# A change to a kernel

A Trainium2 kernel in Tile. Each change is traced through the code before it is run; then its result is given, and at the end why.

## The inputs

From the reference program:

~~~python
D_MODEL = 1024
BATCH = 1
SEQ = 512
DEPTH = 1
SSD_INNER = D_MODEL
SSD_HEAD_DIM = 64
SSD_HEADS = SSD_INNER // SSD_HEAD_DIM
SSD_GROUPS = 4
SSD_STATE = 128
SSD_CHUNK = 128
SSD_CONV = 4
SSD_BC = SSD_GROUPS * SSD_STATE
SSD_CONV_CH = SSD_INNER + 2 * SSD_BC
DT_MIN = 0.001
DT_MAX = 0.1
ATT_HEAD_DIM = 64
ATT_HEADS = D_MODEL // 128
ATT_INNER = ATT_HEADS * ATT_HEAD_DIM
Q_BLOCK = 128
N_GROUPS = 4
EXPERTS_PER_GROUP = 4
N_EXPERTS = N_GROUPS * EXPERTS_PER_GROUP
TOP_K = 2
EXPERT_FF = D_MODEL // 2
IN_SIZES = (SSD_INNER, SSD_CONV_CH, SSD_HEADS, ATT_INNER, ATT_INNER, ATT_INNER, ATT_HEADS, D_MODEL, D_MODEL)
N_IN = sum(IN_SIZES)
N_MOD = 6
DEEPNORM_ALPHA = (2 * DEPTH) ** 0.25
DEEPNORM_BETA = (8 * DEPTH) ** -0.25
LN_EPS = 1e-5
kernel_name = 'hybrid_ssd_fox_hmoe_deepnorm_adaln'
~~~

The reference program's inputs, by name, type and shape:

~~~text
x: float32 [1, 512, 1024]
c: float32 [1, 1024]
w_mod: float32 [1, 1024, 6144]
b_mod: float32 [1, 6144]
w_in: float32 [1, 1024, 6680]
conv_w: float32 [1, 4, 2048]
conv_b: float32 [1, 2048]
dt_bias: float32 [1, 16]
a_log: float32 [1, 16]
d_skip: float32 [1, 16]
ssd_norm_w: float32 [1, 1024]
forget_b: float32 [1, 8]
w_ssd_o: float32 [1, 1024, 1024]
w_att_o: float32 [1, 512, 1024]
w_o: float32 [1, 1024, 1024]
ln1_g: float32 [1, 1024]
ln1_b: float32 [1, 1024]
w_router_group: float32 [1, 1024, 4]
b_router_group: float32 [1, 4]
w_router_expert: float32 [1, 1024, 16]
b_router_expert: float32 [1, 16]
w_gate: float32 [1, 16, 1024, 512]
w_up: float32 [1, 16, 1024, 512]
w_down: float32 [1, 16, 512, 1024]
ln2_g: float32 [1, 1024]
ln2_b: float32 [1, 1024]
~~~

## The kernel

This version passes the check below. Parts that the changes do not touch are left out, as marked.

~~~python
from contextlib import ExitStack, contextmanager
import concourse.bass as bass
import concourse.tile as tile
from concourse import mybir
from concourse.bass import ds
from concourse.masks import make_identity
from concourse._compat import with_exitstack
F32 = mybir.dt.float32
F32R = mybir.dt.float32r
BF16 = mybir.dt.bfloat16
I32 = mybir.dt.int32
AF = mybir.ActivationFunctionType
ALU = mybir.AluOpType
AX = mybir.AxisListType
P = 128
S = 512
D = 1024
NT = S // P
KT = D // P
FF = 512
NE = 16
ALPHA = 2.0 ** 0.25
EPS = 1e-5
NEG = -1.0e30
BIG = 32768.0
UNIT = 512
EVAC = 400
LA, SA = 1, 2
W3 = 4
XS = 3
S0, S1 = 5, 6
AHEAD = [6] * 13
class Chunk:
    def __init__(self, mem, tl, u0, n):
        self.mem, self.tl, self.u0, self.n = mem, tl, u0, n
        self.ap = mem.tiles[tl][:, u0 * UNIT:(u0 + n) * UNIT]
    def v(self, *dims):
        n = 1
        for d in dims:
            n *= d
        a = self.ap[:, :n]
        if len(dims) == 1:
            return a
        if len(dims) == 2:
            return a.rearrange("p (a b) -> p a b", b=dims[1])
        return a.rearrange("p (a b c) -> p a b c", b=dims[1], c=dims[2])
    def free(self):
        self.mem.free(self)
class Mem:
    def __init__(self, pool, name, n_units, dtype, per_tile=4):
        self.tiles, self.state, self.clock, self.name, self.kept, self.packed = [], [], 0, name, 0, False
        while n_units > 0:
            n = min(per_tile, n_units)
            self.tiles.append(pool.tile([P, n * UNIT], dtype, name=f"{name}{len(self.tiles)}"))
            self.state.append([0] * n)
            n_units -= n
    def room(self, n, reserve=0):
        if sum(x is not None for st in self.state for x in st) < n + reserve:
            return False
        return any(None not in st[u:u + n] for st in self.state for u in range(0, len(st) - n + 1, n))
    def alloc(self, n):
        best = None
        for t, st in enumerate(self.state):
            for u in range(0, len(st) - n + 1, n):
                run = st[u:u + n]
                if None in run:
                    continue
                key = (n < 4 and t < self.kept, self.packed and None not in st, max(run), t, u)
                if best is None or key < best:
                    best = key
        if best is None:
            raise RuntimeError(f"{self.name}: no room for {n} units: {self.state}")
        t, u = best[-2:]
        for i in range(u, u + n):
            self.state[t][i] = None
        return Chunk(self, t, u, n)
    def free(self, ch):
        self.clock += 1
        for i in range(ch.u0, ch.u0 + ch.n):
            assert self.state[ch.tl][i] is None
            self.state[ch.tl][i] = self.clock
class Banks:
    def __init__(self, tiles):
        self.tiles, self.i = tiles, 0
    def get(self):
        self.i += 1
        return self.tiles[(self.i - 1) % len(self.tiles)]
@with_exitstack
def hybrid_layer(ctx: ExitStack, tc: tile.TileContext, A, out, dump=None):
    nc = tc.nc
    def dbg(name, ap):
        if dump is not None and name in dump:
            nc.sync.dma_start(dump[name], ap)
    cp = ctx.enter_context(tc.tile_pool(name="cp", bufs=1))
    psp = ctx.enter_context(tc.tile_pool(name="psp", bufs=1, space=bass.MemoryType.PSUM))
    banks = [psp.tile([P, 512], F32, name=f"bank{i}") for i in range(8)]
    mm = Banks(banks[0:3])
    tr = Banks(banks[3:5])
    sc = Banks(banks[5:8])
    FM = Mem(cp, "fm", 46, F32)
    RM = Mem(cp, "rm", 48, F32R)
    FM.kept = 4
# ... lines 103 to 106 left out
    def row_bcast(src, n, off=0):
        return bass.AP(tensor=src.tensor, offset=src.offset + off, ap=[[0, P], [1, n]])
    xts = []
    for i in range(NT):
        c_ = FM.alloc(2)
        nc.sync.dma_start(c_.v(D), x2[i * P:(i + 1) * P, :])
        xts.append(c_)
    rwc = FM.alloc(1)
    rw = rwc.ap[0:112, 0:P]
# ... lines 116 to 120 left out
    ident = cp.tile([P, P], F32, name="ident")
    make_identity(nc, ident)
    itf = cp.tile([P, P], F32, name="itf")
    nc.gpsimd.iota(itf, pattern=[[1, P]], base=0, channel_multiplier=0, allow_small_or_imprecise_dtypes=True)
    pcol = cp.tile([P, 1], F32, name="pcol")
    nc.gpsimd.iota(pcol, pattern=[[1, 1]], base=0, channel_multiplier=1, allow_small_or_imprecise_dtypes=True)
    tri = cp.tile([P, P], F32, name="tri")
    nc.vector.tensor_scalar(tri, itf, pcol, None, op0=ALU.is_ge)
    negm = cp.tile([P, P], F32, name="negm")
    nc.vector.tensor_scalar(negm, itf, pcol, NEG, op0=ALU.is_gt, op1=ALU.mult)
    ones = cp.tile([P, P], F32, name="ones")
    nc.vector.memset(ones, 1.0)
    epsc = cp.tile([P, 1], F32, name="epsc")
    nc.vector.memset(epsc, EPS)
    bias24 = cp.tile([P, 24], F32, name="bias24")
    nc.sync.dma_start(bias24[:, 0:16], row_bcast(A["dt_bias"], 16))
    nc.sync.dma_start(bias24[:, 16:24], row_bcast(A["forget_b"], 8))
    nega = cp.tile([P, 16], F32, name="nega")
    nc.sync.dma_start(nega, row_bcast(A["a_log"], 16))
    dsk = cp.tile([P, 8], F32, name="dsk")
# ... lines 141 to 148 left out
    nc.sync.dma_start(wdf[:, :, 16:24], w_in_k[:, :, 4624:4632])
    colp = tr.get()
    nc.tensor.transpose(colp[:, 0:112], rw, ident[0:112, 0:112])
    cols = cp.tile([P, 112], F32, name="cols")
# ... lines 153 to 155 left out
    ctan = cp.tile([P, KT], F32, name="ctan")
    nc.scalar.activation(ctan, cols[:, 0:8], AF.Tanh, scale=0.5)
    cact = cp.tile([P, KT], F32, name="cact")
    nc.vector.scalar_tensor_tensor(cact, ctan, 1.0, cols[:, 0:8], op0=ALU.add, op1=ALU.mult)
    nc.vector.tensor_scalar(cact, cact, 0.5, None, op0=ALU.mult)
    def ln_stats(src, name):
        st = cp.tile([P, 2, 6], F32, name=f"st_{name}")
        mv = cp.tile([P, 4], F32, name=f"mv_{name}")
        for hf in range(2):
            nc.vector.bn_stats(st[:, hf, :], src[:, hf * 512:(hf + 1) * 512])
        nc.vector.bn_aggr(mv[:, 0:2], st)
        nc.scalar.activation(mv[:, 2:3], mv[:, 1:2], AF.Sqrt, bias=epsc)
        nc.vector.reciprocal(mv[:, 2:3], mv[:, 2:3])
        return mv
# ... lines 170 to 174 left out
    def split(hi, lo, src):
        nc.scalar.copy(hi, src)
        nc.vector.tensor_tensor(lo, src, hi.bitcast(F32), op=ALU.subtract)
    class Stream:
        def __init__(self):
            self.raws, self.parts, self.raw_of = [], [], {}
            self.nload = self.nsplit = self.ntake = 0
            self.load_ahead, self.split_ahead = 3, 2
        def add(self, units, loads, parts):
            for n, part in enumerate(parts):
                self.parts.append((len(self.raws), n == len(parts) - 1) + part)
            self.raws.append((units, loads))
        def load(self, upto, must):
            while self.nload < len(self.raws) and self.nload <= upto:
                units, loads = self.raws[self.nload]
                if self.nload > must and not FM.room(units):
                    return
                raw = FM.alloc(units)
                loads(raw)
                self.raw_of[self.nload] = raw
                self.nload += 1
        def pump(self):
            pos = self.ntake
            while True:
                if self.nsplit < len(self.parts):
                    at = self.parts[self.nsplit][0]
                    self.load(at + self.load_ahead, at if self.nsplit <= pos else -1)
                if self.nsplit >= len(self.parts) or self.nsplit > pos + self.split_ahead:
                    return
                r, last, units, view, shape = self.parts[self.nsplit]
                if r >= self.nload or (self.nsplit > pos and not RM.room(2 * units)):
                    return
                hi = RM.alloc(units)
                if self.nsplit > pos and not RM.room(units):
                    hi.free()
                    return
                lo = RM.alloc(units)
                hv, lv = hi.v(*shape), lo.v(*shape)
                split(hv, lv, view(self.raw_of[r]))
                if last:
                    self.raw_of.pop(r).free()
                self.parts[self.nsplit] = (r, hi, lo, hv, lv)
                self.nsplit += 1
        def take(self):
            self.pump()
            self.ntake += 1
            r = self.parts[self.ntake - 1][1:]
            self.parts[self.ntake - 1] = (self.parts[self.ntake - 1][0],)
            return r
    ws = Stream()
    def add_cols(w, offs, k_tiles=KT):
        wk = w.rearrange("(k p) n -> p k n", p=P)
        n = len(offs)
        def loads(raw):
            r = raw.v(k_tiles, n * P)
            j = 0
            while j < n:
                m = 1
                while j + m < n and offs[j + m] == offs[j] + m * P:
                    m += 1
                nc.sync.dma_start(r[:, :, j * P:(j + m) * P], wk[:, :, offs[j]:offs[j] + m * P])
                j += m
        def view(j):
            return lambda raw: raw.v(k_tiles, n * P)[:, :, j * P:(j + 1) * P]
        u = k_tiles * P // UNIT
        ws.add(u * n, loads, [(u, view(j), (k_tiles, P)) for j in range(n)])
    def rows_of(w, k0, nk):
        return w.rearrange("(k p) n -> p k n", p=P)[:, k0:k0 + nk, :]
    def add_rows(w, k0, nk, n):
        def loads(raw):
            nc.sync.dma_start(raw.v(nk, n), rows_of(w, k0, nk))
        def view(t):
            return lambda raw: raw.v(2, D)[:, t, :]
        ws.add(4, loads, [(2, view(t), (D,)) for t in range(2)])
# ... lines 249 to 262 left out
    for k0 in range(0, KT, 2):
        add_rows(A["w_o"][0], k0, 2, D)
    wg_all, wu_all, wd_all = A["w_gate"][0], A["w_up"][0], A["w_down"][0]
    class Experts:
        def __init__(self, experts, raws, parts):
            self.src = []
            for wg_, wu_, wd_ in experts:
                for w in (wg_, wu_):
                    self.src += [(rows_of(w, k0, 4), 4, FF) for k0 in (0, 4)]
                self.src += [(rows_of(wd_, k0, 2), 2, D) for k0 in (0, 2)]
            self.raws, self.parts = raws, parts
            self.state = (0, 0, 0, 0)
        @property
        def state(self):
            return self.nload, self.nsplit, self.ntake, self.ndrop
        @state.setter
        def state(self, st):
            self.nload, self.nsplit, self.ntake, self.ndrop = st
        def load(self):
            while self.nload < len(self.src) and self.nload - self.nsplit // 2 < len(self.raws):
                src, nk, n = self.src[self.nload]
                nc.sync.dma_start(self.raws[self.nload % len(self.raws)].v(nk, n), src)
                self.nload += 1
        def pump(self, ahead):
            self.load()
            while self.nsplit < min(self.ntake + ahead, 2 * len(self.src), self.ndrop + len(self.parts),
                                    2 * self.nload):
                n = self.nsplit
                hi, lo = self.parts[n % len(self.parts)]
                split(hi, lo, self.raws[n // 2 % len(self.raws)].v(2, D)[:, n % 2, :])
                self.nsplit += 1
                self.load()
        def take(self, ahead):
            self.pump(1 + ahead)
            self.ntake += 1
            assert self.nsplit >= self.ntake, (self.state, len(self.raws), len(self.parts))
            return self.parts[(self.ntake - 1) % len(self.parts)]
        def drop(self):
            self.ndrop += 1
    ew = Experts([(wg_all[e], wu_all[e], wd_all[e]) for e in range(NE)], [], [])
    w_mod_k = w_mod.rearrange("(k p) n -> p k n", p=P)
    modc = cp.tile([P, 16], F32, name="modc")
    def mod_chunk(c0s, accs):
        raws = []
        for c0 in c0s:
            raws.append(FM.alloc(4))
            nc.sync.dma_start(raws[-1].v(KT, 256), w_mod_k[:, :, c0:c0 + 256])
        for k in range(KT):
            for raw, acc in zip(raws, accs):
                r = raw.v(KT, 256)[:, k, :]
                if k == 0:
                    nc.vector.tensor_scalar(acc, r, cact[:, 0:1], None, op0=ALU.mult)
                else:
                    nc.vector.scalar_tensor_tensor(acc, r, cact[:, k:k + 1], acc, op0=ALU.mult, op1=ALU.add)
        for raw in raws:
            raw.free()
    def mm3(pt, whi, wlo, act, nk, ks=None):
        for k in ks if ks is not None else range(nk):
            ah, al = act[k]
            nc.tensor.matmul(pt, whi[:, k, :], ah.ap, start=(k == 0), stop=False)
            nc.tensor.matmul(pt, whi[:, k, :], al.ap, start=False, stop=False)
            nc.tensor.matmul(pt, wlo[:, k, :], ah.ap, start=False, stop=(k == nk - 1))
    acc6 = banks[0:3] + banks[5:8]
    hT = []
    for j in range(4):
        accs = [FM.alloc(1), FM.alloc(1)]
        mod_chunk([D + j * 256, j * 256], [a.v(256) for a in accs])
        for sc_, acc in zip((1, 0), accs):
            pt = tr.get()
            for t in range(2):
                nc.tensor.matmul(pt[:, t:t + 1], acc.v(256)[:, t * P:(t + 1) * P], ones[:, 0:1], start=True, stop=True)
            o = 8 * sc_ + 2 * j
            nc.vector.scalar_tensor_tensor(modc[:, o:o + 2], pt[:, 0:2], float(sc_), cols[:, 8 + o:10 + o],
                                           op0=ALU.add, op1=ALU.add)
            acc.free()
        ws.load(j, -1)
        for k in (2 * j, 2 * j + 1):
            pt = tr.get()
            for i in range(NT):
                nc.tensor.transpose(pt[:, i * P:(i + 1) * P], xts[i].v(D)[:, k * P:(k + 1) * P], ident)
            hi, lo, full = RM.alloc(1), RM.alloc(1), FM.alloc(1)
            nc.scalar.activation(hi.ap, pt, AF.Identity, bias=modc[:, k:k + 1], scale=modc[:, 8 + k:9 + k])
            nc.scalar.activation(full.ap, pt, AF.Identity, bias=modc[:, k:k + 1], scale=modc[:, 8 + k:9 + k])
            nc.vector.tensor_tensor(lo.ap, full.ap, hi.ap.bitcast(F32), op=ALU.subtract)
            dbg(f"hT{k}", full.ap)
            full.free()
            hT.append((hi, lo))
        if j == 0:
            ws.load_ahead, ws.split_ahead = 0, 1
# ... lines 352 to 357 left out
    for c_ in xts:
        c_.free()
    def proj(act, nk):
        hi, lo, hv, lv = ws.take()
        pt = mm.get()
        mm3(pt, hv, lv, act, nk)
        hi.free()
        lo.free()
        return pt
    hp = ExitStack()
    hp.enter_context(tc.high_priority(100000))
    wdr = cp.tile([P, KT, 48], F32R, name="wdr")
# ... lines 370 to 372 left out
    i2 = cp.tile([48, 24], F32, name="i2")
# ... lines 374 to 386 left out
    for nm in ("pre", "npre", "u", "s", "s2", "pl", "sp", "a24", "tot", "dtoe"):
        sm[nm] = cp.tile([P, NT, 24], F32, name=f"sm_{nm}")
# ... lines 389 to 413 left out
    r64 = cp.tile([P, NT, 64], F32, name="r64")
    nc.vector.memset(r64, 0.0)
    nc.vector.tensor_copy(r64[:, :, 0:24], cs)
    fo = cp.tile([P, 8], F32, name="fo")
# ... lines 418 to 437 left out
    self32 = cp.tile([64, 32], F32, name="self32")
    nc.vector.tensor_tensor(self32, ident[0:64, 0:32], ident[0:64, 32:64], op=ALU.add)
    selT = cp.tile([64, 24], F32R, name="selT")
# ... lines 441 to 465 left out
    for hi, lo, _, _ in first:
        hi.free()
        lo.free()
    def proj_in():
        return ready.pop(0) if ready else proj(hT, KT)
    for g in range(4):
# ... lines 472 to 534 left out
        for t in range(2):
            j = 2 * g + t
            Ms = []
            for hh in range(2):
# ... lines 539 to 541 left out
                M = FM.alloc(1)
# ... lines 543 to 550 left out
            E = FM.alloc(1)
# ... lines 552 to 590 left out
    for j in range(8):
        nc.vector.scalar_tensor_tensor(gun[j].ap, gun[j].ap, cols[:, 104 + j:105 + j], ssq.ap,
                                       op0=ALU.mult, op1=ALU.mult)
        hi, lo = RM.alloc(1), RM.alloc(1)
        nc.scalar.copy(hi.ap, gun[j].ap)
        nc.vector.tensor_tensor(lo.ap, gun[j].ap, hi.ap.bitcast(F32), op=ALU.subtract)
        dbg(f"g{j}", gun[j].ap)
        gun[j].free()
        gT.append((hi, lo))
    ssq.free()
    oF = []
    for j in range(4):
# ... lines 603 to 605 left out
        nc.scalar.copy(vv.ap, proj(hT, KT))
        pt = tr.get()
        for c in range(NT):
            nc.tensor.transpose(pt[:, c * P:(c + 1) * P], vv.ap[:, c * P:(c + 1) * P], ident)
# ... lines 610 to 613 left out
        mxs = cp.tile([P, 2, NT, 2], F32, name=f"mxs{j}")
        for hh in range(2):
            h = 2 * j + hh
            hs = slice(hh * 64, (hh + 1) * 64)
            pf = sc.get()
            nc.tensor.matmul(pf, selT[:, 16 + h:17 + h].to_broadcast([64, P]), rowsR, start=True, stop=True)
            nf, nfm = FM.alloc(1), FM.alloc(1)
            nc.scalar.mul(nf.ap, pf, -1.0)
            nc.vector.tensor_tensor(nfm.v(NT, P), nf.v(NT, P), negm[:, None, :].to_broadcast([P, NT, P]), op=ALU.add)
            for i in range(NT):
                w = (i + 1) * P
                ps = sc.get()
                if ps is po:
                    ps = sc.get()
                nc.tensor.matmul(ps[:, 0:w], q.ap[hs, i * P:(i + 1) * P], kk.ap[hs, 0:w], start=True, stop=True)
                L = FM.alloc(1)
                fq = fcs[:, i, h:h + 1]
# ... lines 631 to 636 left out
                sm_ = mxs[:, hh, i, 1:2]
                nc.vector.tensor_reduce(mx, L.ap[:, 0:w], axis=AX.X, op=ALU.max, negate=True)
                nc.scalar.activation(L.ap[:, 0:w], L.ap[:, 0:w], AF.Exp, bias=mx, accum_out=sm_)
                nc.vector.reciprocal(sm_, sm_)
                nc.vector.tensor_scalar(L.ap[:, 0:w], L.ap[:, 0:w], sm_, None, op0=ALU.mult)
                pp = tr.get()
                for c in range(i + 1):
                    nc.tensor.transpose(pp[:, c * P:(c + 1) * P], L.ap[:, c * P:(c + 1) * P], ident)
                L.free()
                PT = FM.alloc(1)
# ... lines 647 to 657 left out
        nc.scalar.copy(o.ap, po)
        dbg(f"o{j}", o.ap)
        oF.append(o)
        for t in (q, kk, vt):
            t.free()
    rowsC.free()
    wr = cp.tile([P, KT, 20], F32, name="wr")
    nc.sync.dma_start(wr[:, :, 0:4], A["w_router_group"][0].rearrange("(k p) n -> p k n", p=P))
    nc.sync.dma_start(wr[:, :, 4:20], A["w_router_expert"][0].rearrange("(k p) n -> p k n", p=P))
    br = cp.tile([P, 20], F32, name="br")
# ... lines 668 to 670 left out
    def mod_row(idx, plus, row, col=None):
        def piece(j):
# ... lines 673 to 675 left out
            bt = cp.tile([1, 256], F32, name=f"bt{idx}_{j}", tag="bt", bufs=2)
            nc.sync.dma_start(bt, b_mod[0:1, idx * D + j * 256:idx * D + (j + 1) * 256])
            nc.vector.tensor_tensor(a[0:1], a[0:1], bt, op=ALU.add)
            pt = tr.get()
            nc.tensor.matmul(pt[:, 0:256], ones, a, start=True, stop=True)
            if col is not None:
                for t in range(2):
                    nc.tensor.matmul(pt[:, 256 + t:257 + t], a[:, t * P:(t + 1) * P], ones[:, 0:1],
                                     start=True, stop=True)
                nc.vector.tensor_scalar(col[:, 2 * j:2 * j + 2], pt[:, 256:258], plus, None, op0=ALU.add)
            nc.vector.tensor_scalar(row[:, j * 256:(j + 1) * 256], pt[:, 0:256], plus, None, op0=ALU.add)
            acc.free()
        todo.extend((lambda j=j: piece(j)) for j in range(4))
    gt1c, gt2c, sc2c, sh2c = (FM.alloc(2) for _ in range(4))
    gt1, gt2, sc2, sh2 = (c_.v(D) for c_ in (gt1c, gt2c, sc2c, sh2c))
    col2 = cp.tile([P, 2, KT], F32, name="col2")
    mod_row(2, 1.0, gt1)
# ... lines 693 to 695 left out
    def some():
        if todo:
            todo.pop(0)()
    ys = []
    for j in range(8):
        pt = proj(gT, KT)
        y = FM.alloc(1)
        nc.scalar.mul(y.ap, pt, 0.5)
        ys.append(y)
        some()
    for hi, lo in gT:
# ... lines 707 to 709 left out
    for j in range(4):
        hi, lo = RM.alloc(1), RM.alloc(1)
        nc.scalar.copy(hi.ap, oF[j].ap)
        nc.vector.tensor_tensor(lo.ap, oF[j].ap, hi.ap.bitcast(F32), op=ALU.subtract)
        oF[j].free()
        oT.append((hi, lo))
    ya = []
    for j in range(8):
        pt = proj(oT, 4)
        y = FM.alloc(1)
        nc.scalar.mul(y.ap, pt, 0.5)
        ya.append(y)
        some()
    for hi, lo in oT:
        hi.free()
        lo.free()
    mg = []
    for j in range(8):
        for y in (ys[j], ya[j]):
# ... lines 729 to 733 left out
        nc.vector.tensor_tensor(ys[j].ap, ys[j].ap, ya[j].ap, op=ALU.add)
        hi, lo = RM.alloc(1), RM.alloc(1)
        nc.scalar.copy(hi.ap, ys[j].ap)
        nc.vector.tensor_tensor(lo.ap, ys[j].ap, hi.ap.bitcast(F32), op=ALU.subtract)
        dbg(f"m{j}", ys[j].ap)
        ys[j].free()
        ya[j].free()
        mg.append((hi, lo))
    for hi, lo in hT:
        hi.free()
        lo.free()
    rtc = [FM.alloc(4), 0]
    def rtile(nm, shape, dt=F32):
        if dt is not F32:
            return cp.tile(shape, dt, name=f"rt_{nm}")
        n = 1
        for d in shape[1:]:
            n *= d
        a = rtc[0].ap[:, rtc[1]:rtc[1] + n]
        rtc[1] += -(-n // 2) * 2
        assert rtc[1] <= 4 * UNIT
        for ax_ in range(len(shape) - 1, 1, -1):
            a = a.rearrange("p (a b) -> p a b", b=shape[ax_]) if ax_ == len(shape) - 1 else \
                a.rearrange("p (a b) c -> p a b c", b=shape[ax_])
        return a
# ... lines 759 to 772 left out
    nc.vector.memset(bigb[:, 0:1], BIG / P)
    while todo:
        some()
    ln1c = FM.alloc(4)
    ln1g, ln1b = (ln1c.v(2, D)[:, t, :] for t in range(2))
    nc.sync.dma_start(ln1g, row_bcast(A["ln1_g"], D))
    nc.sync.dma_start(ln1b, row_bcast(A["ln1_b"], D))
    wo = [ws.take() for _ in range(KT)]
    xrc = [FM.alloc(4) for _ in range(2)]
    xrs = [c_.v(2, D)[:, t, :] for c_ in xrc for t in range(2)]
    for i in range(NT):
        nc.sync.dma_start(xrs[i], x2[i * P:(i + 1) * P, :])
    for _ in range(W3):
        ew.raws.append(FM.alloc(4))
    ew.load()
    lg = rtile("lg", [P, NT, 20])
    gm, m1c, m2c, tmx = (rtile(n, [P, NT]) for n in ("gm", "m1c", "m2c", "tmx"))
    tg, pen = rtile("tg", [P, NT, 4]), rtile("pen", [P, NT, 4])
    t16, em, oh1, oh2, rk = (rtile(n, [P, NT, 16]) for n in ("t16", "em", "oh1", "oh2", "rk"))
    selb = rtile("selb", [P, NT, 16], BF16)
    mm2 = Banks([banks[0], banks[1], banks[2], banks[5]])
    blg, brk = banks[6], banks[7]
    def first_max(mx, src, t, tm, dst=None):
        nc.vector.tensor_reduce(mx, src, axis=AX.X, op=ALU.max)
        nc.vector.scalar_tensor_tensor(t, src, mx, rev[:, 0:t.shape[-1]], op0=ALU.is_equal, op1=ALU.mult)
        nc.vector.tensor_reduce(tm, t, axis=AX.X, op=ALU.max)
        if dst is not None:
            nc.vector.tensor_scalar(dst, t, tm, None, op0=ALU.is_equal)
    def route(i):
        nc.vector.tensor_tensor(lg[:, i, :], blg[:, i * 20:(i + 1) * 20], br, op=ALU.add)
        tm = tmx[:, i:i + 1]
        first_max(gm[:, i:i + 1], lg[:, i, 0:4], tg[:, i, :], tm)
        nc.vector.tensor_scalar(pen[:, i, :], tg[:, i, :], tm, NEG, op0=ALU.not_equal, op1=ALU.mult)
        nc.vector.tensor_tensor(em[:, i, :].rearrange("p (g e) -> p g e", e=4),
                                lg[:, i, 4:20].rearrange("p (g e) -> p g e", e=4),
                                pen[:, i, :].unsqueeze(2).to_broadcast([P, 4, 4]), op=ALU.add)
        first_max(m1c[:, i:i + 1], em[:, i, :], t16[:, i, :], tm, oh1[:, i, :])
        nc.vector.scalar_tensor_tensor(em[:, i, :], oh1[:, i, :], 2.0 * NEG, em[:, i, :], op0=ALU.mult, op1=ALU.add)
        first_max(m2c[:, i:i + 1], em[:, i, :], t16[:, i, :], tm)
        nc.vector.scalar_tensor_tensor(selb[:, i, :], t16[:, i, :], tm, oh1[:, i, :], op0=ALU.is_equal, op1=ALU.add)
    def ranks(i):
        pr = brk[:, i * 16:(i + 1) * 16]
        for c in range(i):
            nc.tensor.matmul(pr, onesb, selb[:, c, :], start=(c == 0), stop=False)
        nc.tensor.matmul(pr, trisb, selb[:, i, :], start=(i == 0), stop=True)
        return nc.vector.scalar_tensor_tensor(rk[:, i, :], pr, 1.0, selb[:, i, :], op0=ALU.add, op1=ALU.mult)
    @contextmanager
    def in_order(engines):
        traced = nc.cur_bb.bb.instructions
        n, prev = len(traced), {}
        yield
        for ins in traced[n:]:
            if ins.engine in engines:
                if ins.engine in prev:
                    tc.add_manual_dep(ins, prev[ins.engine], mybir.DependencyInfo(
                        mybir.DependencyClass.NoSync, mybir.DependencyReason.DATA), reason="in_order")
                prev[ins.engine] = ins.name
    h2s, h2Ts, wps = [None] * NT, [None] * NT, [None] * NT
    def w_o(i):
        wps[i] = [mm2.get(), mm2.get()]
        tsl = slice(i * P, (i + 1) * P)
        for halves in ((0,), (1,)) if i == NT - 1 else ((0, 1),):
            for k in range(KT):
                mh, ml = mg[k]
                wh, wl = wo[k][0:2]
                for sta, mov in ((mh, wh), (mh, wl), (ml, wh)):
                    for hf in halves:
                        nc.tensor.matmul(wps[i][hf], sta.ap[:, tsl], mov.ap[:, hf * 512:(hf + 1) * 512],
                                         start=(k == 0 and sta is mh and mov is wh),
                                         stop=(k == KT - 1 and sta is ml))
    def norms(i):
        r, mv = xrs[i], cp.tile([P, 8], F32, name=f"mv_{i}")
        h2s[i], h2Ts[i] = FM.alloc(2), FM.alloc(2)
        h2, junk = h2s[i].v(D), h2Ts[i].v(D)
        for hf in range(2):
            hs = slice(hf * 512, (hf + 1) * 512)
            nc.vector.tensor_tensor(h2[:, hs], wps[i][hf], gt1[:, hs], op=ALU.mult)
        nc.vector.scalar_tensor_tensor(r, r, ALPHA, h2, op0=ALU.mult, op1=ALU.add, accum_out=mv[:, 0:1])
        for n, (dst, gain, bias, acc) in enumerate(((r, ln1g, ln1b, mv[:, 4:5]), (h2, sc2, sh2, None))):
            m_, v_ = mv[:, 4 * n + 1:4 * n + 2], mv[:, 4 * n + 2:4 * n + 3]
            nc.vector.tensor_scalar(m_, mv[:, 4 * n:4 * n + 1], -1.0 / D, None, op0=ALU.mult)
            nc.scalar.activation(junk, r, AF.Square, bias=m_, accum_out=v_)
            nc.scalar.activation(v_, v_, AF.Sqrt, bias=epsc, scale=1.0 / D)
            if dst is r:
                nc.vector.scalar_tensor_tensor(h2, r, m_, gain, op0=ALU.add, op1=ALU.mult)
            else:
                nc.vector.scalar_tensor_tensor(h2, r, m_, gain, op0=ALU.add, op1=ALU.mult)
            nc.vector.reciprocal(v_, v_)
            if acc is not None:
                nc.vector.scalar_tensor_tensor(dst, h2, v_, bias, op0=ALU.mult, op1=ALU.add, accum_out=acc)
            else:
                nc.vector.scalar_tensor_tensor(dst, h2, v_, bias, op0=ALU.mult, op1=ALU.add)
        nc.sync.dma_start(h2d[i * P:(i + 1) * P, :], h2)
    def logits(i):
        h2T, h2 = h2Ts[i].v(D), h2s[i].v(D)
        for hf in range(2):
            pt = tr.get()
            for k in range(4):
                nc.tensor.transpose(pt[:, k * P:(k + 1) * P], h2[:, (4 * hf + k) * P:(4 * hf + k + 1) * P], ident)
            nc.scalar.copy(h2T[:, hf * 512:(hf + 1) * 512], pt)
        h2s[i].free()
        for k in range(KT):
            nc.tensor.matmul(blg[:, i * 20:(i + 1) * 20], h2T[:, k * P:(k + 1) * P], wr[:, k, :],
                             start=(k == 0), stop=(k == KT - 1))
        h2Ts[i].free()
        keep_x1(i)
    def keep_x1(i):
        r = xrs[i]
        nc.scalar.mul(r, r, ALPHA)
        nc.sync.dma_start(moed[i * P:(i + 1) * P, :], r)
    def last(i, between):
        r = xrs[i]
        h2a, h2b = h2s[i] = FM.alloc(2), FM.alloc(2)
        h2Ts[i] = FM.alloc(2)
        t, h2, h2T = h2a.v(D), h2b.v(D), h2Ts[i].v(D)
        halves = [slice(hf * 512, (hf + 1) * 512) for hf in range(2)]
        st = cp.tile([P, 2, 6], F32, name="st_l")
        mv = cp.tile([P, 4], F32, name="mv_l")
        def stat():
            nc.vector.bn_aggr(mv[:, 0:2], st)
            nc.scalar.activation(mv[:, 2:3], mv[:, 1:2], AF.Sqrt, bias=epsc)
            nc.vector.reciprocal(mv[:, 2:3], mv[:, 2:3])
        for hf, hs in enumerate(halves):
            nc.vector.tensor_tensor(t[:, hs], wps[i][hf], gt1[:, hs], op=ALU.mult)
            nc.vector.scalar_tensor_tensor(r[:, hs], r[:, hs], ALPHA, t[:, hs], op0=ALU.mult, op1=ALU.add)
            nc.vector.bn_stats(st[:, hf, :], r[:, hs])
        stat()
        for hf, hs in enumerate(halves):
            nc.vector.scalar_tensor_tensor(r[:, hs], r[:, hs], mv[:, 0:1], ln1g[:, hs], op0=ALU.subtract, op1=ALU.mult)
            nc.vector.scalar_tensor_tensor(r[:, hs], r[:, hs], mv[:, 2:3], ln1b[:, hs], op0=ALU.mult, op1=ALU.add)
            nc.vector.bn_stats(st[:, hf, :], r[:, hs])
        stat()
        nc.vector.scalar_tensor_tensor(mv[:, 3:4], mv[:, 0:1], -1.0, mv[:, 2:3], op0=ALU.mult, op1=ALU.mult)
        for hf, hs in enumerate(halves):
            nc.scalar.activation(t[:, hs], r[:, hs], AF.Identity, bias=mv[:, 3:4], scale=mv[:, 2:3])
        for hf, hs in enumerate(halves):
            nc.vector.tensor_tensor(h2[:, hs], t[:, hs], sc2[:, hs], op=ALU.mult)
            nc.vector.tensor_tensor(h2[:, hs], h2[:, hs], sh2[:, hs], op=ALU.add)
        nc.sync.dma_start(h2d[i * P:(i + 1) * P, :], h2)
        for hf in range(2):
            pt = tr.get()
            for k in range(4 * hf, 4 * hf + 4):
                nc.tensor.transpose(pt[:, k % 4 * P:(k % 4 + 1) * P], t[:, k * P:(k + 1) * P], ident)
            for k in range(4 * hf, 4 * hf + 4):
                nc.scalar.activation(h2T[:, k * P:(k + 1) * P], pt[:, k % 4 * P:(k % 4 + 1) * P], AF.Identity,
                                     bias=col2[:, 1, k:k + 1], scale=col2[:, 0, k:k + 1])
        between()
        for k in range(KT):
            nc.tensor.matmul(blg[:, i * 20:(i + 1) * 20], h2T[:, k * P:(k + 1) * P], wr[:, k, :],
                             start=(k == 0), stop=(k == KT - 1))
        keep_x1(i)
        for c_ in (h2a, h2b, h2Ts[i]):
            c_.free()
    ET = mybir.EngineType
    def between():
        route(2)
        for i in range(3):
            ranks(i)
    with in_order((ET.PE, ET.DVE, ET.Activation)):
        w_o(0)
        w_o(1)
        norms(0)
        logits(0)
        norms(1)
        w_o(2)
        route(0)
        logits(1)
        ew.raws.append(xrc[0])
        ew.load()
        norms(2)
        w_o(3)
        route(1)
        logits(2)
        last(3, between)
        ew.raws.append(ln1c)
        ew.raws.append(xrc[1])
        ew.load()
        route(3)
        ranks(3)
    for hi, lo in mg:
        hi.free()
        lo.free()
    for t in wo:
        t[0].free()
        t[1].free()
    for c_ in (gt1c, sc2c, sh2c):
        c_.free()
    dbg("lg", lg)
    bg, bua, bub, by0, by1 = banks[0], banks[1], banks[2], banks[5], banks[6]
    tr = Banks([banks[3], banks[4]])
    bix = banks[7]
    RM.packed = True
    xTb = [(RM.alloc(2), RM.alloc(2)) for _ in range(2)]
    hTb = [(RM.alloc(1), RM.alloc(1)) for _ in range(2)]
    while RM.room(4):
        c_ = RM.alloc(4)
        ew.parts.append((c_.ap[:, 0:D], c_.ap[:, D:2 * D]))
    FM.packed = True
    xgb = [FM.alloc(2) for _ in range(2)]
    for c_ in xgb:
        nc.gpsimd.memset(c_.v(D), 0.0)
    yob = [FM.alloc(2) for _ in range(3)]
    sgs = [FM.alloc(1) for _ in range(2)]
    while FM.room(4):
        ew.raws.append(FM.alloc(4))
    ohb = rtile("ohb", [P, 2, NT, P], BF16)
    ohx = rtile("ohx", [P, NT, P], BF16)
    rkx = rtile("rkx", [P, NT])
    ixs = [rtile(f"ix{t}", [P, 1], I32) for t in range(5)]
    gws = [rtile(f"gw{t}", [P, 1]) for t in range(5)]
    def onehots(oh, ranks):
        for c in range(NT):
            nc.vector.tensor_scalar(oh[:, c, :], itb, ranks[:, c:c + 1], None, op0=ALU.is_equal)
    def tokens(t, oh, xg, au, n0=0, n1=5):
        pi = bix[:, 64 + n0:64 + n1]
        nc.tensor.matmul(pi, onesb, bigb[:, n0:n1], start=True, stop=False)
        for c in range(NT):
            nc.tensor.matmul(pi, oh[:, c, :], au(c)[:, n0:n1], start=False, stop=(c == NT - 1))
        if n0 == 0:
            nc.vector.tensor_scalar(ixs[t], bix[:, 64:65], bix[:, 65:66], None, op0=ALU.add)
            nc.gpsimd.indirect_dma_start(out=xg.v(D), out_offset=None, in_=h2d[:, :],
                                         in_offset=bass.IndirectOffsetOnAxis(ap=ixs[t][:, 0:1], axis=0),
                                         bounds_check=S - 1, oob_is_err=False)
        if n1 == 5:
            nc.vector.tensor_reduce(gws[t], bix[:, 66:69], axis=AX.X, op=ALU.add)
    def base_tokens(e, n0=0, n1=5):
        tokens(e % 4, ohb[:, e % 2], xgb[e % 2], lambda c: aux[:, c, e, :], n0, n1)
    def x_split(xg, dst):
        hi, lo = dst
        for hf in range(2):
            pt = tr.get()
            for k in range(4):
                nc.tensor.transpose(pt[:, k * P:(k + 1) * P], xg.v(D)[:, (4 * hf + k) * P:(4 * hf + k + 1) * P], ident)
            sl = slice(hf * 512, (hf + 1) * 512)
            nc.scalar.copy(hi.v(D)[:, sl], pt)
            nc.vector.tensor_tensor(lo.v(D)[:, sl], pt, hi.v(D)[:, sl].bitcast(F32), op=ALU.subtract)
    def gates_of_all():
        ge = rtile("ge", [P, NT, 4])
        nc.vector.tensor_tensor(ge, lg[:, :, 0:4], gm.unsqueeze(2).to_broadcast([P, NT, 4]), op=ALU.subtract)
        nc.scalar.activation(ge, ge, AF.Exp)
        gp, ew, p1, p2 = (rtile(n, [P, NT]) for n in ("gp", "ew", "p1", "p2"))
        nc.vector.tensor_tensor(ew, m2c, m1c, op=ALU.subtract)
        nc.scalar.activation(ew, ew, AF.Exp)
        nc.vector.tensor_tensor(oh2, selb, oh1, op=ALU.subtract)
        nc.vector.tensor_reduce(gp, ge, axis=AX.X, op=ALU.add)
        nc.vector.scalar_tensor_tensor(p1, ew, 1.0, gp, op0=ALU.add, op1=ALU.mult)
        nc.vector.reciprocal(p1, p1)
        nc.vector.tensor_tensor(p2, p1, ew, op=ALU.mult)
        nc.vector.tensor_tensor(oh1, oh1, p1.unsqueeze(2).to_broadcast([P, NT, 16]), op=ALU.mult)
        nc.vector.tensor_tensor(oh2, oh2, p2.unsqueeze(2).to_broadcast([P, NT, 16]), op=ALU.mult)
        gates = rtile("gates", [P, NT, 16])
        nc.vector.tensor_tensor(gates, oh1, oh2, op=ALU.add)
        dbg("gates", gates)
        for t in range(3):
            nc.vector.tensor_copy(aux[:, :, :, 2 + t], gates)
            if t < 2:
                nc.vector.tensor_tensor(gates, gates, aux[:, :, :, 2 + t], op=ALU.subtract)
        base_tokens(0, 2, 5)
    MAXO = 4
    cnt = rtile("cnt", [P, 16])
    cnti = rtile("cnti", [P, 17], I32)
    ext = rtile("ext", [P, 2, 16])
    nov = rtile("nov", [P, 1])
    def counts():
        pc = bix[:, 72:88]
        for c in range(NT):
            nc.tensor.matmul(pc, onesb, selb[:, c, :], start=(c == 0), stop=(c == NT - 1))
        nc.vector.tensor_copy(cnt, pc)
        nc.vector.tensor_copy(cnti[:, 0:16], cnt)
        for b in range(2):
            nc.vector.tensor_scalar(ext[:, b, :], cnt, float((b + 2) * P) + 0.5, None, op0=ALU.is_gt)
        nc.vector.tensor_reduce(nov, ext, axis=AX.XY, op=ALU.add)
        nc.vector.tensor_copy(cnti[:, 16:17], nov)
        dbg("cnt", cnt)
    with in_order((ET.DVE, ET.Activation)):
        onehots(ohb[:, 0], rk[:, :, 0])
        base_tokens(0, 0, 2)
        counts()
        onehots(ohb[:, 1], rk[:, :, 1])
        gates_of_all()
        ew.pump(S0)
        x_split(xgb[0], xTb[0])
        ew.pump(S1)
        base_tokens(1)
        onehots(ohb[:, 0], rk[:, :, 2])
    class Ffn:
        def __init__(self, xT, hT_, sg, yo, ys_):
            self.xh, self.xl = xT[0].v(KT, P), xT[1].v(KT, P)
            self.hh, self.hl = hT_
            self.sg, self.yo, self.ys = sg, yo, ys_
        def pair(self, outs, k, wh, wl, first, last, sh, sl):
            for n, (sta, mov) in enumerate(((sh, wh), (sh, wl), (sl, wh))):
                for pt, cs_ in outs:
                    nc.tensor.matmul(pt, sta[:, k, :], mov[:, cs_], start=(first and n == 0), stop=(last and n == 2))
        def up(self, bank, kp, part, cs_):
            hv, lv = (p_.rearrange("p (a b) -> p a b", b=FF) for p_ in part)
            for t in range(2):
                k = 2 * kp + t
                self.pair([(bank, cs_)], k, hv[:, t, :], lv[:, t, :], k == 0, k == 7, self.xh, self.xl)
        def silu(self, bank):
            nc.scalar.activation(self.sg.ap, bank, AF.Silu)
        def hid(self, pu, pt):
            sg = self.sg
            for half in range(2):
                cs_ = slice(half * 256, half * 256 + 256)
                ins = nc.vector.tensor_tensor(sg.ap[:, cs_], sg.ap[:, cs_], pu[:, cs_], op=ALU.mult)
                for t in (2 * half, 2 * half + 1):
                    nc.tensor.transpose(pt[:, t * P:(t + 1) * P], sg.ap[:, t * P:(t + 1) * P], ident)
                nc.scalar.copy(self.hh.ap[:, cs_], pt[:, cs_])
                nc.vector.tensor_tensor(self.hl.ap[:, cs_], pt[:, cs_], self.hh.ap[:, cs_].bitcast(F32),
                                        op=ALU.subtract)
            return ins
        def down(self, kf, part):
            self.pair([(self.ys[0], slice(0, 512)), (self.ys[1], slice(512, 1024))], kf, part[0], part[1],
                      kf == 0, kf == 3, self.hh.v(4, P), self.hl.v(4, P))
        def add(self, t):
            yo = self.yo
            for hf, b in enumerate(self.ys):
                hs = slice(hf * 512, (hf + 1) * 512)
                nc.vector.scalar_tensor_tensor(yo.v(D)[:, hs], b, gws[t], gt2[:, hs], op0=ALU.mult, op1=ALU.mult)
            nc.gpsimd.indirect_dma_start(out=moed[:, :], out_offset=bass.IndirectOffsetOnAxis(ap=ixs[t][:, 0:1], axis=0),
                                         in_=yo.v(D), in_offset=None, bounds_check=S - 1, oob_is_err=False,
                                         compute_op=ALU.add)
    def expert(e, strm, more=False, before=None):
        o = 1 - e % 2
        f = Ffn(xTb[e % 2], hTb[e % 2], sgs[e % 2], yob[e % 2], (by0, by1))
        fx = Ffn(xTb[o], hTb[o], sgs[o], yob[2], (bg, bua))
        if strm is ew and e + 2 < NE:
            base_tokens(e + 2)
        if more:
            nc.vector.tensor_scalar(rkx, rk[:, :, e], float(P), None, op0=ALU.subtract)
            onehots(ohx, rkx)
            tokens(4, ohx, yob[2], lambda c: aux[:, c, e, :])
        if before is not None:
            before()
        kept = []
        def part(n, run):
            p_ = strm.take(AHEAD[n])
            run(p_)
            if more and n < 8:
                kept.append(p_)
            else:
                strm.drop()
        for kp in range(4):
            part(kp, lambda p_: f.up(bg, kp, p_, slice(0, 512)))
        f.silu(bg)
        for kp in range(4):
            part(4 + kp, lambda p_: f.up(bua, kp, p_, slice(0, 512)))
            if more and kp == XS:
                x_split(yob[2], xTb[o])
        ins = f.hid(bua, bub)
        with tc.issue_after(ins.ins):
            if more:
                for kp in range(8):
                    fx.up((by0, by1)[kp // 4], kp % 4, kept[kp], slice(0, 512))
                    strm.drop()
                    strm.pump(AHEAD[8])
                    if kp == 3:
                        fx.silu(by0)
                fx.hid(by1, bub)
            if strm is ew and e + 1 < NE:
                x_split(xgb[o], xTb[o])
                if e + 3 < NE:
                    onehots(ohb[:, o], rk[:, :, e + 3])
            def downs(kf, p_):
                f.down(kf, p_)
                if more:
                    fx.down(kf, p_)
            for kf in range(4):
                part(8 + kf, lambda p_: downs(kf, p_))
            if more:
                fx.add(4)
            strm.pump(AHEAD[12])
        return f
    n_toks = [nc.values_load(cnti[0:1, e:e + 1], min_val=0, max_val=S) for e in range(NE)]
    finish = None
    for e in range(NE):
        at = ew.state, tr.i
        with tc.If(n_toks[e] <= P) as cmp:
            f = expert(e, ew, before=finish)
        after = ew.state
        ew.state, tr.i = at
        with cmp.Else():
            expert(e, ew, True, finish)
        assert after == ew.state
        finish = lambda f=f, e=e: f.add(e % 4)
    r_ = [c_.v(2, D) for c_ in ew.raws[-3:]]
    ln2g, ln2b, ms, junk = r_[0][:, 0, :], r_[0][:, 1, :], [q_[:, t, :] for q_ in r_[1:] for t in range(2)], yob[0].v(D)
    nc.sync.dma_start(ln2g, row_bcast(A["ln2_g"], D))
    nc.sync.dma_start(ln2b, row_bcast(A["ln2_b"], D))
# ... lines 1163 to 1189 left out
    def over(t):
# ... lines 1191 to 1193 left out
        strm = Experts([[w[ds(e_reg, 1)].rearrange("e k n -> (e k) n") for w in (wg_all, wu_all, wd_all)]],
                       ew.raws[:-3], ew.parts)
        strm.pump(AHEAD[12])
        nc.vector.tensor_tensor(rkt, rk, ohe[:, t:t + 1, :].to_broadcast([P, NT, 16]), op=ALU.mult)
        nc.vector.tensor_reduce(rkx, rkt, axis=AX.X, op=ALU.add)
        nc.vector.tensor_scalar(rkx, rkx, ob[:, t:t + 1], None, op0=ALU.subtract)
# ... lines 1200 to 1203 left out
        nc.vector.tensor_copy(auxc, auxf)
        onehots(ohx, rkx)
        tokens(t % 2, ohx, xgb[t % 2], lambda c: auxc[:, c, :])
        x_split(xgb[t % 2], xTb[t % 2])
        expert(t, strm).add(t % 2)
    with ExitStack() as nest:
        for t in range(MAXO):
            nest.enter_context(tc.If(n_over > t))
# ... lines 1212 to 1214 left out
    for i in range(NT):
        m = ms[i]
        if i % 2:
            mv = cp.tile([P, 4], F32, name=f"mv_c{i}")
# ... lines 1219 to 1231 left out
_INS = ['x', 'c', 'w_mod', 'b_mod', 'w_in', 'conv_w', 'conv_b', 'dt_bias', 'a_log', 'd_skip', 'ssd_norm_w',
        'forget_b', 'w_ssd_o', 'w_att_o', 'w_o', 'ln1_g', 'ln1_b', 'w_router_group', 'b_router_group',
        'w_router_expert', 'b_router_expert', 'w_gate', 'w_up', 'w_down', 'ln2_g', 'ln2_b']
def kernel(**inputs):
# ... lines 1236 to 1242 left out
    for name in _INS:
        a = _np.ascontiguousarray(inputs[name])
        arrays[f"in_{name}"] = a
        args[name] = nc.dram_tensor(f"in_{name}", a.shape, _mybir.dt.from_np(a.dtype), kind="ExternalInput").ap()
    out = nc.dram_tensor("out_0", (1, S, D), F32, kind="ExternalOutput").ap()
    with _tile.TileContext(nc) as tc:
        hybrid_layer(tc, args, out)
    r = _run(nc, [arrays], core_ids=[0])
    return r.results[0]["out_0"]
~~~

## The check

Each version is built for the chip and then run in the instruction-level simulator with its race detector on. The run must end, and the outputs must be finite and agree with the reference within bounds. A version can fail by a data race, a semaphore race, a deadlock, NaN or inf, wrong values, a read of memory that it has not written, or a refusal by the build. The simulator fills memory that was never written with NaN and refuses most reads of bytes that still belong to an earlier tile. Tile gives a tile its slot at its first write; tiles of one tag take their slots in the order in which the code first writes them, while other ready work may be reordered; a deadlock over slots is found when the kernel is built. The race detector takes semaphore waits and drains, with what follows from them, as order. Queue order serves between TensorE's matmuls and transposes, except in the row-tile case below; on another engine it does not order a compute instruction's write after an earlier compute instruction's read, whatever the distance. It also counts as data races, when nothing orders them, two engines on one PSUM bank and 32-partition quadrant, reads included; two matmuls from different row tiles of one tiling mode into one bank and quadrant; and two Pool instructions in which different Q7 cores both read or both write the same 16 partitions, the cores being counted from each operand's start partition. A wait on an engine's compute instruction covers its earlier compute instructions. Most reads of SBUF or PSUM bytes last written under another tensor's name are refused, padding included.

## Change 1, to the kernel above

~~~diff
--- before.py
+++ after.py
@@ -28,7 +28,7 @@
 LA, SA = 1, 2
 W3 = 4
 XS = 3
-S0, S1 = 5, 6
+S0, S1, S2 = 2, 4, 6
 AHEAD = [6] * 13
 class Chunk:
     def __init__(self, mem, tl, u0, n):
@@ -916,65 +916,41 @@
             for k in range(4 * hf, 4 * hf + 4):
                 nc.scalar.activation(h2T[:, k * P:(k + 1) * P], pt[:, k % 4 * P:(k % 4 + 1) * P], AF.Identity,
                                      bias=col2[:, 1, k:k + 1], scale=col2[:, 0, k:k + 1])
-        between()
         for k in range(KT):
             nc.tensor.matmul(blg[:, i * 20:(i + 1) * 20], h2T[:, k * P:(k + 1) * P], wr[:, k, :],
                              start=(k == 0), stop=(k == KT - 1))
+        between()
         keep_x1(i)
         for c_ in (h2a, h2b, h2Ts[i]):
             c_.free()
     ET = mybir.EngineType
-    def between():
-        route(2)
-        for i in range(3):
-            ranks(i)
-    with in_order((ET.PE, ET.DVE, ET.Activation)):
-        w_o(0)
-        w_o(1)
-        norms(0)
-        logits(0)
-        norms(1)
-        w_o(2)
-        route(0)
-        logits(1)
-        ew.raws.append(xrc[0])
-        ew.load()
-        norms(2)
-        w_o(3)
-        route(1)
-        logits(2)
-        last(3, between)
+    bg, bua, bub, by0, by1 = banks[0], banks[1], banks[2], banks[5], banks[6]
+    bix = banks[7]
+    xTb, hTb, xgb, yob, sgs = [], [], [], [], []
+    def setup_experts():
+        for hi, lo in mg:
+            hi.free()
+            lo.free()
+        for t in wo:
+            t[0].free()
+            t[1].free()
+        for c_ in (gt1c, sc2c, sh2c):
+            c_.free()
+        RM.packed = FM.packed = True
+        for _ in range(2):
+            xTb.append((RM.alloc(2), RM.alloc(2)))
+            hTb.append((RM.alloc(1), RM.alloc(1)))
+        while RM.room(4):
+            c_ = RM.alloc(4)
+            ew.parts.append((c_.ap[:, 0:D], c_.ap[:, D:2 * D]))
+        xgb.extend(FM.alloc(2) for _ in range(2))
+        for c_ in xgb:
+            nc.gpsimd.memset(c_.v(D), 0.0)
+        yob.extend(FM.alloc(2) for _ in range(3))
+        sgs.extend(FM.alloc(1) for _ in range(2))
         ew.raws.append(ln1c)
         ew.raws.append(xrc[1])
         ew.load()
-        route(3)
-        ranks(3)
-    for hi, lo in mg:
-        hi.free()
-        lo.free()
-    for t in wo:
-        t[0].free()
-        t[1].free()
-    for c_ in (gt1c, sc2c, sh2c):
-        c_.free()
-    dbg("lg", lg)
-    bg, bua, bub, by0, by1 = banks[0], banks[1], banks[2], banks[5], banks[6]
-    tr = Banks([banks[3], banks[4]])
-    bix = banks[7]
-    RM.packed = True
-    xTb = [(RM.alloc(2), RM.alloc(2)) for _ in range(2)]
-    hTb = [(RM.alloc(1), RM.alloc(1)) for _ in range(2)]
-    while RM.room(4):
-        c_ = RM.alloc(4)
-        ew.parts.append((c_.ap[:, 0:D], c_.ap[:, D:2 * D]))
-    FM.packed = True
-    xgb = [FM.alloc(2) for _ in range(2)]
-    for c_ in xgb:
-        nc.gpsimd.memset(c_.v(D), 0.0)
-    yob = [FM.alloc(2) for _ in range(3)]
-    sgs = [FM.alloc(1) for _ in range(2)]
-    while FM.room(4):
-        ew.raws.append(FM.alloc(4))
     ohb = rtile("ohb", [P, 2, NT, P], BF16)
     ohx = rtile("ohx", [P, NT, P], BF16)
     rkx = rtile("rkx", [P, NT])
@@ -1027,7 +1003,6 @@
             nc.vector.tensor_copy(aux[:, :, :, 2 + t], gates)
             if t < 2:
                 nc.vector.tensor_tensor(gates, gates, aux[:, :, :, 2 + t], op=ALU.subtract)
-        base_tokens(0, 2, 5)
     MAXO = 4
     cnt = rtile("cnt", [P, 16])
     cnti = rtile("cnti", [P, 17], I32)
@@ -1044,17 +1019,43 @@
         nc.vector.tensor_reduce(nov, ext, axis=AX.XY, op=ALU.add)
         nc.vector.tensor_copy(cnti[:, 16:17], nov)
         dbg("cnt", cnt)
-    with in_order((ET.DVE, ET.Activation)):
+    def start_experts():
         onehots(ohb[:, 0], rk[:, :, 0])
         base_tokens(0, 0, 2)
         counts()
         onehots(ohb[:, 1], rk[:, :, 1])
+        ew.pump(S1)
+        x_split(xgb[0], xTb[0])
+        ew.pump(S2)
+        base_tokens(1)
         gates_of_all()
+        base_tokens(0, 2, 5)
+        onehots(ohb[:, 0], rk[:, :, 2])
+    def between():
+        route(2)
+        for i in range(3):
+            ranks(i)
+    with in_order((ET.PE, ET.DVE, ET.Activation)):
+        w_o(0)
+        w_o(1)
+        norms(0)
+        logits(0)
+        norms(1)
+        w_o(2)
+        route(0)
+        logits(1)
+        ew.raws.append(xrc[0])
+        ew.load()
+        norms(2)
+        w_o(3)
+        route(1)
+        logits(2)
+        last(3, between)
+        setup_experts()
         ew.pump(S0)
-        x_split(xgb[0], xTb[0])
-        ew.pump(S1)
-        base_tokens(1)
-        onehots(ohb[:, 0], rk[:, :, 2])
+        route(3)
+        ranks(3)
+        start_experts()
     class Ffn:
         def __init__(self, xT, hT_, sg, yo, ys_):
             self.xh, self.xl = xT[0].v(KT, P), xT[1].v(KT, P)
~~~

### Trace

1. The diff, hunk by hunk.
 - Constants: `S0, S1` 5, 6 become `S0, S1, S2 = 2, 4, 6`, the pump depths for `ew`.
 - `last`: `between()` moves from before to after the tile-3 logits matmuls into `blg` (banks[6]); it runs `route(2)` and `ranks(0..2)` into `brk` (banks[7]).
 - The frees and the allocations of `xTb`, `hTb`, `ew.parts`, `xgb`, `yob` and `sgs` move into `setup_experts()`, called after `last`. Both `packed` flags are set together. The appends of `ln1c` and `xrc[1]` follow the allocations.
 - Removed: `tr = Banks([banks[3], banks[4]])`, `dbg("lg", lg)` and `while FM.room(4): ew.raws.append(...)`.
 - `gates_of_all` loses its closing `base_tokens(0, 2, 5)`.
 - The second `in_order` block becomes `start_experts()`, inside the first block, so PE is chained too. Its order is now `base_tokens(1)`, `gates_of_all()`, `base_tokens(0, 2, 5)`.

2. `between` after the logits. Does `route(2)` still get its bytes? `logits(2)` wrote `blg[:, 40:60]` earlier, and tile 3 writes 60:80. The `start=(k == 0)` of tile 3 clears written-bits over the bank, not data, as the Trainium skill's PSUM page states. Group 2 had already stopped, so 40:60 keeps its sums. The VectorE read in `route(2)` now follows the tile-3 matmuls on the same bank, and Tile serializes two engines on one bank. This closes.

3. Space in FM: 46 units. At `setup_experts` the live chunks are `rtc` 4, `ln1c` 4, `xrc` 8, four raws 16 and `gt2c` 2, which is 34. `last` has freed its three chunks, and `gt1c`, `sc2c`, `sh2c` are freed first. Then `xgb` 4, `yob` 6 and `sgs` 2 bring 46. Nothing is left, so the removed `while FM.room(4)` could add nothing if every other chunk was freed as the printed frees suggest. `mg` and `wo` are freed before the RM allocations, and those are the same as before. This closes.

4. Ring indices in `Experts`. With four raws, loads 0..3 go to slots 0..3. Appending `xrc[0]` gives length 5 and load 4 goes to slot 4. Appending `ln1c` and `xrc[1]` gives 7, and loads 5 and 6 go to slots 5 and 6. Does a longer modulus remap a pending load? Nothing has been split by then: the first `ew.pump(S0)` follows the appends, and `nsplit` is 0. Each of indices 0..6 gives the same slot under the length at its load and under every later length. `ew.pump(2)` splits two parts of load 0 and lets load 7 go into slot 0, whose raw has then been read. `S1` = 4 and `S2` = 6 continue this. At the end `ew.raws[-3:]` is `xrc[0]`, `ln1c`, `xrc[1]`. This closes.

5. `xrc[1]` holds `xrs[2]` and `xrs[3]`. Its load overwrites bytes that `keep_x1(3)` sends to `moed`. `keep_x1` is traced inside `last`, before the load, and Tile tracks the read of the chunk. `ln1c` is last read by `last` as `ln1g` and `ln1b`, also earlier. Both waits are Tile's to generate. This closes.

6. `tr`: the old name is already `Banks(banks[3:5])`, so banks 3 and 4 stay the ones used. Only the starting parity may change, and `tr.i` is saved and restored around the If.

7. Banks[7] is shared by `brk` columns 0:64 and `bix` columns 64:88. PE order is `ranks(3)`, then `base_tokens(0, 0, 2)`, then `counts`, each a finished group, so a later start destroys no open sum. Column 64 and 65 of `bix` feed `ixs`, and columns 66:69 feed `gws`.

8. Manual edges: `in_order` links each traced instruction to the previous one on the same engine, in trace order. Every data edge also points backward in trace order, so a cycle does not arise from these edges. The values that `route(3)` and `ranks(3)` produce come before `onehots`, which reads `rk`. This closes.

9. Now the reordered body. `base_tokens(1)` uses defaults n0=0, n1=5, so `tokens(1, ohb[:, 1], xgb[1], ...)` runs `nc.tensor.matmul(pi, oh[:, c, :], au(c)[:, n0:n1], ...)` with `au(c)` = `aux[:, c, 1, :]`, columns 0:5, for c = 0..3. Who writes columns 2, 3 and 4? The printed writers are in `gates_of_all`: `nc.vector.tensor_copy(aux[:, :, :, 2 + t], gates)` for t = 0, 1, 2. After the change `gates_of_all()` is called after `base_tokens(1)`. Tile takes dependencies in program order, so the matmul reads first and the copy becomes a later overwrite. In the old order `gates_of_all()` preceded `base_tokens(1)`.

10. Does expert 0 have the same fault? Its first call is `base_tokens(0, 0, 2)`, columns 0 and 1 only, and `base_tokens(0, 2, 5)` comes after `gates_of_all()`, while `ohb[:, 0]` still holds expert 0; only then does `onehots(ohb[:, 0], rk[:, :, 2])` replace it. Expert 0 is right. Expert 1 got no such division.

11. Is `gws[1]` repaired later? `expert(0, ...)` calls `base_tokens(2)`, which fills `gws[2]`; `expert(1)` calls `base_tokens(3)`. `gws[1]` is next rewritten by `base_tokens(5)`, in `expert(3)`. The add for expert 1 runs as `finish` in `expert(2)`: `scalar_tensor_tensor(yo..., b, gws[t], gt2...)` with t = 1. It uses the bad value.

12. What does the read return? `aux` is made in left-out lines (759 to 772). On the printed lines nothing fills columns 2:5 earlier, and the tile's never-written bytes are NaN in the simulator. The one-hot zeros do not hide it: 0 times NaN is NaN, so columns 66:68 of `bix` become NaN for every slot, `tensor_reduce(gws[1], bix[:, 66:69])` is NaN, then `yob`, `moed` and the output. Columns 64 and 65 stay sound, so the gather indices are legal. Had a left-out line cleared `aux`, expert 1 would get gate 0 and the values would be finite but wrong.

13. Weighing. Steps 2 to 8 close. The reading of `aux[:, c, 1, 2:5]` before its writer is fixed by program order and holds on every schedule. The underlying cause is a read of unwritten bytes; it shows itself as NaN at the matmul or in what follows. The forecast is a failure, NaN on the way, with the unwritten-read label and finite wrong values as lesser alternatives.

Verdict before the run: it produces NaN or inf (chance of passing: 4 in 100).

### Result

The version read memory that it had not written, or went out of bounds.

~~~text
RuntimeError: Attempt to read data for sbuf tensor rt_aux_3518 (id: 94) accessed memory that's partially uninitialized
~~~

## Trying a fix

Step 9 found it: `rt_aux` in the message is the tile `aux`, partially unwritten because columns 2:5 still lack gates when `base_tokens(1)` reads them. Expert 1 needs expert 0's division, with its second half after `gates_of_all()`; that keeps the early gather.

~~~diff
--- before.py
+++ after.py
@@ -1028,7 +1028,8 @@
         x_split(xgb[0], xTb[0])
         ew.pump(S2)
-        base_tokens(1)
+        base_tokens(1, 0, 2)
         gates_of_all()
         base_tokens(0, 2, 5)
+        base_tokens(1, 2, 5)
         onehots(ohb[:, 0], rk[:, :, 2])
     def between():
~~~

Only index columns are read before the gates; `gws[0]` and `gws[1]` then follow in turn. `ohb[:, 1]` keeps expert 1 until expert 0 calls `onehots` for expert 3. Each reuse of `bix` starts a finished group anew, and its read precedes the next write. No space is added. The chief risk is a second fault in the longer `in_order` chain or the moved allocations, hidden until now; a pass is likely. Chance of passing: 86 in 100.

The patched version passed the check.

The run confirms that reading only index columns before `gates_of_all()`, and columns 2:5 of expert 1 after it, removes the refusal. It tested both added calls together; the patched version was not run on a chip. The patch cures the fault. It gives up no early gather; only expert 1's gate sum moves behind the gates. The printed later calls, from `base_tokens(2)` on, already follow `gates_of_all()` and need no mending.

## Why change 1 failed

The rule that decides the case is that a matmul's read must follow a write of its bytes under the same tensor's name; it is the checker's. In the kernel before the change, `gates_of_all()` stood ahead of `base_tokens(1)`, and that order protected the call. By the code a chip would be harmed too (not run): `gws[1]` would be summed from stale bytes and would scale expert 1's output.

The trace in hindsight. The cause was right, but the outcome named first was not the one met: the run was refused at the read, which step 13 held only as a lesser alternative. Step 9 decided it, by asking who writes columns 2, 3 and 4 of `aux` before `base_tokens(1)`; steps 10 and 11 correctly cleared expert 0 and followed `gws[1]` to its use.

Step 12 is false at "columns 66:68 of `bix` become NaN for every slot", and step 13 at "it shows itself as NaN at the matmul": the run stopped at the read, so no NaN from it reached `bix`.

Step 12 rested on the left-out creation of `aux`. The result settles that doubt: no left-out line had filled all the bytes read.

To carry over. When a call that reads a table by column range is moved ahead of the function that fills some of those columns, check the call's default bounds against the columns written so far. An earlier call split into index and gate columns does not cover a neighbouring call that still uses the full range.
